# A change to a kernel

A Trainium2 kernel in raw Bass. Each change is traced through the code before it is run; then its result is given, and at the end why.

## The inputs

From the reference program:

~~~python
D_MODEL = 1024
BATCH = 1
SEQ = 512
DEPTH = 2
DEC_BATCH = 8
DEC_SEQ = 8
PAST_LEN = 256
PAGE_SIZE = 128
HEAD_DIM = 64
N_MOBA_HEADS = 4
N_SWA_HEADS = 4
SWA_GROUPS = ((128, 1), (512, 4), (2048, 16))
N_SWA_GROUPS = len(SWA_GROUPS)
N_ATTN_HEADS = N_MOBA_HEADS + N_SWA_GROUPS * N_SWA_HEADS
ATTN_IN = 3 * N_ATTN_HEADS * HEAD_DIM
ATTN_OUT = (N_MOBA_HEADS + N_SWA_HEADS) * HEAD_DIM
MOBA_BLOCK = 256
MOBA_TOPK = 3
Q_BLOCK = 128
ROPE_THETA = 10000.0
GLA_HEADS = 4
GLA_DK = D_MODEL // 2 // GLA_HEADS
GLA_DV = D_MODEL // GLA_HEADS
GLA_RANK = 16
GLA_TAU = 16.0
GLA_CHUNK = 64
GLA_IN = 2 * GLA_HEADS * GLA_DK + 2 * GLA_HEADS * GLA_DV
D_FF = 2816
CONV_W = 3
N_EVEN = (DEPTH + 1) // 2
N_ODD = DEPTH // 2
DN_ALPHA = (2.0 * DEPTH) ** 0.25
DN_BETA = (8.0 * DEPTH) ** -0.25
LN_EPS = 1e-5
RMS_EPS = 1e-6
kernel_name = "moba_dilated_gla_convffn_deepnorm_step"
~~~

The reference program's inputs, by name, type and shape:

~~~text
x_prompt: float32 [1, 512, 1024]
x_sample: float32 [8, 8, 1024]
cache_moba_kv: float32 [1, 20, 128, 2, 4, 64]
state_swa0_kv: float32 [1, 8, 128, 2, 4, 64]
state_swa1_kv: float32 [1, 8, 256, 2, 4, 64]
state_swa2_kv: float32 [1, 8, 256, 2, 4, 64]
state_gla: float32 [1, 8, 4, 128, 256]
state_ffn_conv: float32 [2, 8, 2, 5632]
page_table: int32 [8, 2]
attn_w_in: float32 [1, 1024, 3072]
attn_w_out: float32 [1, 512, 1024]
gla_w_in: float32 [1, 1024, 3072]
gla_w_a1: float32 [1, 1024, 16]
gla_w_a2: float32 [1, 16, 512]
gla_b_a: float32 [1, 512]
gla_norm_g: float32 [1, 256]
gla_w_out: float32 [1, 1024, 1024]
ln_mix_g: float32 [2, 1024]
ln_mix_b: float32 [2, 1024]
ffn_w_up: float32 [2, 1024, 5632]
ffn_conv_w: float32 [2, 3, 5632]
ffn_conv_b: float32 [2, 5632]
ffn_w_down: float32 [2, 2816, 1024]
ln_ffn_g: float32 [2, 1024]
ln_ffn_b: float32 [2, 1024]
~~~

## The kernel

This version passes the check below. Parts that the changes do not touch are left out, as marked.

~~~python
from contextlib import ExitStack
import concourse.bass as bass
from concourse import mybir
F32 = mybir.dt.float32
F32R = mybir.dt.float32r
I32 = mybir.dt.int32
U8 = mybir.dt.uint8
ALU = mybir.AluOpType
ACT = mybir.ActivationFunctionType
AXX = mybir.AxisListType.X
P = 128
D = 1024
KD = D // P
NP = 512
SEQS, T_NEW = 8, 8
NS = SEQS * T_NEW
NT = NP + NS
TILES = [(0, P), (P, P), (2 * P, P), (3 * P, P), (NP, NS)]
NTILE = len(TILES)
PQ = NP // P
HALF = 512
SPLIT = NT // 2
PRE = NP - SPLIT
HD = 64
# ... lines 25 to 27 left out
DOWN_GROUPS = [(k0, min(4, NJ - k0)) for k0 in range(0, NJ, 4)]
SIDE = 2 * SEQS + 4
UP_RUNS = [(1, 0), (0, 0), (1, 1), (0, 1)]
TAIL = 2 + 2 * SEQS
ALPHA = (2.0 * 2) ** 0.25
LN_EPS = 1e-5
RMS_EPS = 1e-6
ATT_SCALE = HD ** -0.5
GH, GK, GV = 4, 128, 256
NLEV = 7
TAU = 16.0
# ... lines 39 to 42 left out
GROUP_AT = [0, 320, 512, 832]
# ... lines 44 to 48 left out
KEY_BLOCKS = [(GROUP_AT[g_] + GROUP_KEPT[g_], NS, g_, None) for g_ in range(4)]
# ... lines 50 to 53 left out
UNIT = 2048
UNITS = ([("attn_in", c, NTILE) for c in range(12)] + [("attn_out", c, NTILE) for c in range(2)]
# ... lines 56 to 59 left out
UNIT_NO = {(k, c): n for n, (k, c, _) in enumerate(UNITS)}
STEPS_BEFORE = [sum(s for _, _, s in UNITS[:n]) for n in range(len(UNITS) + 1)]
# ... lines 62 to 77 left out
def unit_width(n):
    kind, c, _ = UNITS[n]
    if kind in ("down0", "down1"):
        return DOWN_GROUPS[c % len(DOWN_GROUPS)][1] * HALF
    return KD * P if kind == "gla_a1" else UNIT
LEV_WITH_SAMPLE = [l < 3 or l == NLEV for l in range(NLEV + 1)]
LEV_BEFORE = [sum(1 + w for w in LEV_WITH_SAMPLE[:l]) for l in range(NLEV + 2)]
LEV_ALL = LEV_BEFORE[-1]
LEV_FIRST = 6
HEAD_STEPS = PQ + SEQS
def levels_done(m):
    h, l = divmod(m, NLEV + 1)
    return h * LEV_ALL + LEV_BEFORE[l + 1]
def decayed_of(m):
# ... lines 92 to 97 stand in the diff
K_STORES, stores_ = [], [0] * ROPED
for r_ in range(4 * NTILE):
    c_, t_ = divmod(r_, NTILE)
# ... lines 101 to 103 left out
class Count:
    def __init__(self, sem):
        self.sem, self.n = sem, 0
    def one(self):
        self.n += 1
        return 1
def build_program(nc, io):
    with ExitStack() as ctx:
        def sb(name, shape, dt=F32):
            return ctx.enter_context(nc.sbuf_tensor(name, shape, dt))
        def sem(name):
            return ctx.enter_context(nc.semaphore(name))
        SBUF_FIRST = 16512
        def at_place(name, shape, first, dt=F32):
            return nc.alloc_sbuf_tensor_at(name, shape, dt, offset=SBUF_FIRST + 4 * first)
        SLOT = NT + NS
        x_reg = at_place("x_reg", [P, NTILE * D], 0)
        xh_reg = at_place("xh_reg", [P, KD * SLOT], 5120, F32R)
        xl_reg = at_place("xl_reg", [P, KD * SLOT], 10240, F32R)
        raw = at_place("raw", [P, 2, UNIT], 15360)
        w_hi = at_place("w_hi", [P, 2, UNIT], 19456, F32R)
        w_lo = at_place("w_lo", [P, 2, UNIT], 23552, F32R)
        ident = at_place("ident", [P, P], 27648)
        ln_stats = at_place("ln_stats", [P, NTILE, 2, 6], 27776)
        ln_mv = at_place("ln_mv", [P, NTILE, 2], 27840)
# ... lines 129 to 135 stand in the diff
        v_cache_reg = at_place("v_cache_reg", [P, 4 * UNIT], 19456)
        ps = ctx.enter_context(nc.psum_tensor("ps", [P, 8, HALF], F32))
        TURN = (5, 6)
# ... lines 139 to 141 left out
        def cut(region, at, n):
            return region[:, at:at + n]
# ... lines 144 to 194 left out
        ext_s = cut(arena, 21240, 320).rearrange("p (u v s n) -> p u v s n", u=2, v=2, s=SEQS)
        conv_y = cut(arena, 21560, 4 * NT).rearrange("p (u v n) -> p u v n", u=2, v=2)
        fj = cut(arena, 23864, 2 * 2 * SIDE).rearrange("p (u v r) -> p u v r", u=2, v=2)
        tl = cut(arena, 23944, 4 * TAIL).rearrange("p (u v r) -> p u v r", u=2, v=2)
        g_v = cut(arena, 0, 5120).rearrange("p (t c) -> p t c", t=NTILE)
        g_r = cut(arena, 5120, 5120).rearrange("p (t c) -> p t c", t=NTILE)
        g_q = cut(arena, 10240, GH * NT).rearrange("p (h n) -> p h n", h=GH)
        g_k = cut(arena, 12544, GH * NT).rearrange("p (h n) -> p h n", h=GH)
        g_b = cut(arena, 14848, GH * NT).rearrange("p (h n) -> p h n", h=GH)
# ... lines 204 to 211 stand in the diff
        mask_words = cut(arena, 17152, (NLEV + 1) * P).bitcast(I32).rearrange("p (l c) -> p l c", l=NLEV + 1)
        g_small = cut(arena, 19712, 64)
        g_ss = g_small[:, 0:20].rearrange("p (t h) -> p t h", t=NTILE)
        g_rs = g_small[:, 20:40].rearrange("p (t h) -> p t h", t=NTILE)
        g_ba = g_small[:, 40:44]
        g_norm = cut(arena, 19776, GV)
        seq_of_row = cut(arena, 20032, SEQS)[0:NS, :]
        g_reset = cut(arena, 20064, NT)
        g_a2 = cut(arena, 20640, 512)
# ... lines 221 to 237 stand in the diff
        consts_loaded = sem("consts_loaded")
        pages_loaded = sem("pages_loaded")
        raw_loaded = [sem(f"raw_loaded{i}") for i in range(2)]
        hi_done = sem("hi_done")
        lo_done = sem("lo_done")
# ... lines 243 to 245 left out
        low_half = sem("low_half")
        steps = sem("steps")
        turned = sem("turned")
        turned_out = sem("turned_out")
        vec = sem("vec")
# ... lines 251 to 289 left out
        tail_ready = sem("tail_ready")
        tail_turned = sem("tail_turned")
# ... lines 292 to 300 stand in the diff
        low_filled = sem("low_filled")
        gates = sem("gates")
        tok_read = sem("tok_read")
        r_gate = sem("r_gate")
        scanned = sem("scanned")
        lev_zero = sem("lev_zero")
        lev_diff = sem("lev_diff")
        lev_exp = sem("lev_exp")
# ... lines 309 to 315 stand in the diff
        go_read = sem("go_read")
        gs_read = sem("gs_read")
        y_ready = sem("y_ready")
# ... lines 319 to 321 left out
        def query_tile(n):
            return PQ - 1 - n // 2
        P_BLOCKS = [(qi + 1) + min(qi + 1, 2) + 2 * (qi + 1) for qi in range(PQ)]
# ... lines 325 to 327 left out
        PAIRS = 2 * PQ
        PAIR_BATCH = [UP0 + sum(2 * P_BATCH[query_tile(m)] for m in range(n)) for n in range(PAIRS + 1)]
        BATCH_BEFORE_SAMPLE = PAIR_BATCH[PAIRS]
        KEYS_TURNED = {step: BATCH_BEFORE_SAMPLE + sum(2 * GROUP_BLOCKS[g] for _, g in KEY_STEPS[:i + 1])
                       for i, step in enumerate(KEY_STEPS)}
# ... lines 333 to 346 stand in the diff
        block = ctx.enter_context(nc.Block())
        def unit_source(n):
# ... lines 349 to 355 stand in the diff
                w = io["ffn_w_down"][int(kind[-1])]
                (k0, kn), c0, cn = DOWN_GROUPS[c % len(DOWN_GROUPS)], c // len(DOWN_GROUPS) * HALF, HALF
            elif kind == "gla_qk":
                w, k0, kn, c0, cn = io["gla_w_in"][0], 0, KD, c * 2 * P, 2 * P
            else:
                w, k0, kn, c0, cn = io["gla_w_a1"][0], 0, KD, 0, 16
            src = w[k0 * P:(k0 + kn) * P, c0:c0 + cn].rearrange("(k p) c -> p k c", p=P)
            dst = raw[:, n % 2, 0:unit_width(n)].rearrange("p (k c) -> p k c", k=kn)[:, :, 0:cn]
# ... lines 364 to 367 left out
        def _(sp):
            def load_unit(n):
                if n >= 2:
                    sp.wait_ge(lo_done, n - 1)
                for dst, src in unit_source(n):
                    sp.dma_start(dst, src).then_inc(raw_loaded[n % 2], 16)
            def load_x(t, done):
                n = TILES[t][1]
                src = io["x_prompt"][0, t * P:(t + 1) * P, :] if t < PQ else io["x_sample"].rearrange("s t c -> (s t) c")
# ... lines 377 to 488 left out
            sp.dma_start(g_norm, io["gla_norm_g"][0:1, :].partition_broadcast(P).rearrange("q o c -> q (o c)")).then_inc(gla_loaded, 16)
            sp.dma_start(seq_of_row, io["seq_of_row"]).then_inc(gla_loaded, 16)
            out = UNIT_NO[("gla_out", 0)]
            for n in range(UNIT_NO[("gla_qk", 2)], out + 2):
# ... lines 493 to 510 stand in the diff
            ffn_down(1, 0)
        @block.tensor
        def _(pe):
            batch = Count(turned)
            def turn(pieces):
                bank = TURN[batch.n % 2]
                if batch.n >= 2:
                    pe.wait_ge(turned_out, batch.n - 1)
                if batch.n - 2 in LO_BATCHES:
                    pe.wait_ge(x_lo, LO_BATCHES.index(batch.n - 2) + 1)
                for col, src in pieces:
                    rows, cols = src.shape
                    last = pe.transpose(ps[0:cols, bank, col:col + rows], src, ident[0:rows, 0:rows])
                last.then_inc(turned, batch.one())
# ... lines 525 to 824 left out
            def level_products(m):
# ... lines 826 to 828 left out
                if m >= 2:
                    pe.wait_ge(lev_read, levels_done(m - 2))
                if g is not None:
                    pe.wait_ge(lev_ready, g + 1)
                for c in range(PQ):
                    mm = pe.matmul(ps[:, TURN[m % 2], c * P:(c + 1) * P], kk[:, c * P:(c + 1) * P], qq[:, c * P:(c + 1) * P],
                                   start=True, stop=True)
                mm.then_inc(lev_prod, 1)
# ... lines 837 to 843 stand in the diff
                unit_here(n)
                for t in range(NTILE):
                    if c >= 1 and not late:
                        pe.wait_ge(tok_read, (c - 1) * NTILE + t + 1)
                    project(n, t, 4 * late, 4, not late, bool(late))
# ... lines 849 to 902 stand in the diff
            def y_here(c, t):
                if c == 0:
                    if t + 1 < NTILE:
                        turn_y(t + 1)
                    pe.wait_ge(turned_out, BATCH_Y + 2 * t + 2)
                    lo_here(BATCH_Y, 2 * t + 2)
# ... lines 909 to 911 left out
        def _(act):
            batch = Count(turned_out)
            def take(dst, src_view):
                act.wait_ge(turned, batch.n + 1)
                act.activation(dst, src_view(ps[:, TURN[batch.n % 2], :]), ACT.Copy).then_inc(turned_out, batch.one())
# ... lines 917 to 1126 left out
            for run in range(2):
                ins = act.activation(g_t1[0:16, run * SPLIT:(run + 1) * SPLIT], ps[0:16, (4, 7)[run], 0:SPLIT], ACT.Copy)
            ins.then_inc(fm_read, 1)
# ... lines 1130 to 1134 left out
            act.activation(g_tmp, zz, ACT.Abs).then_inc(gates, 1)
            act.wait_ge(gates, 1)
            act.activation(g_tmp, g_tmp, ACT.Exp, scale=-1.0).then_inc(gates, 1)
            act.wait_ge(gates, 2)
            act.activation(g_tmp, g_tmp, ACT.Ln, bias=1.0).then_inc(gates, 1)
            def decay(m):
                g = decayed_of(m) if m < LEVEL_STEPS else None
                if g is not None:
                    act.wait_ge(lev_diff, g + 1)
# ... lines 1144 to 1202 stand in the diff
                split_hi(UNIT_NO[("gla_out", c)] + 1)
            ln_roots(2)
            ffn(1)
            ln_roots(3)
        @block.vector
        def _(dve):
            vs = Count(vec)
            def settle():
                dve.wait_ge(vec, vs.n)
            dve.memset(eps_ln[:, 0:1], LN_EPS)
            dve.memset(eps_ln[:, 1:2], RMS_EPS).then_inc(vec, vs.one())
            def split_lo(n):
                dve.wait_ge(hi_done, n + 1)
                a = unit_width(n)
                dve.tensor_tensor(w_lo[:, n % 2, 0:a], raw[:, n % 2, 0:a], w_hi[:, n % 2, 0:a].bitcast(F32),
                                  ALU.subtract).then_inc(lo_done, 1)
            def batch_lo(b, k0, r0, n, places):
                dve.wait_ge(turned_out, b + 1)
                for place in places:
                    ins = dve.tensor_tensor(place, ps[:, TURN[b % 2], :].rearrange("p (j c) -> p j c", j=4)[:, :, 0:n],
# ... lines 1223 to 1269 left out
            def add_low_half(dst, count, done):
                dve.wait_ge(low_half, count)
                dve.tensor_tensor(dst, ps[NS:P, PQ, :], dst, ALU.add).then_inc(done, 1)
# ... lines 1273 to 1402 left out
            def residual_ln(stage, duty, first_batch):
                units = NORM_UNITS[stage]
                per_half = len(units) // 2
                sums = 0
                for i, (c, t) in enumerate(norm_steps(stage)):
                    if t == 0 and c < len(units) - 1:
                        duty(c)
                    half, late = divmod(c, per_half)
                    if late < per_half - 1:
                        continue
                    sums += 1
                    residual(stage, half, t, STEPS_BEFORE[units[0]] + i + 1, 2 * stage * NTILE + sums)
                    if half == 1:
                        normalise(stage, t)
                        if t == 3 and first_batch is not None:
                            for before in range(3):
                                x_los(first_batch, before)
                if first_batch is not None:
                    x_los(first_batch, 3)
                    x_los(first_batch, 4)
                    dve.wait_ge(lo_done, units[-1] + 2)
# ... lines 1424 to 1517 left out
            def decayed(m):
# ... lines 1519 to 1533 left out
                dve.tensor_tensor(blocks(lev_k[:, g % 2], ncol, half)[:, :, 0, :], k[:, :, 0, :], e[:, :, 0, :],
                                  ALU.mult).then_inc(lev_ready, 1)
            def placed(m):
                h, l = divmod(m, NLEV + 1)
                n = levels_done(m) - 1 - LEV_WITH_SAMPLE[l]
                dve.wait_ge(lev_prod, n + 1)
                if n:
                    dve.wait_ge(lev_read, n)
                else:
                    dve.wait_ge(lev_zero, 6)
                a = att[h]
                mask = g_mask[:, l:l + 1, :].to_broadcast([P, PQ, P])
                dve.copy_predicated(a[:, 0:NP].rearrange("p (c n) -> p c n", c=PQ), mask,
                                    ps[:, TURN[m % 2], :].rearrange("p (c n) -> p c n", c=PQ)).then_inc(lev_read, 1)
                if LEV_WITH_SAMPLE[l]:
                    dve.wait_ge(lev_prod, n + 2)
                    dve.copy_predicated(a[0:NS, NP:NT], g_mask[0:NS, l, 0:NS], ps[0:NS, 7, 0:NS]).then_inc(lev_read, 1)
            def add_low_half_of_vr(c):
                add_low_half((g_v if c < 2 else g_r)[0:NS, PQ, (c % 2) * HALF:(c % 2 + 1) * HALF], 3 + c, tok_read)
            differences(0)
            differences(1)
# ... lines 1555 to 1560 stand in the diff
                        split_lo(UNIT_NO[("gla_vr", i)] + 1)
                    m = i * NTILE + t - LEV_FIRST
                    if not 0 <= m < LEVEL_STEPS:
# ... lines 1564 to 1566 left out
                    if t == 1 and i % 2 == 0:
                        add_low_half_of_vr(i // 2 - 1)
# ... lines 1569 to 1671 stand in the diff
        def _(pool):
            pool.dma_start(ident[:, :], io["ident"]).then_inc(consts_loaded, 16)
# ... lines 1674 to 1679 left out
            def store_piece(src, t, g, a, done):
                if not pieces_of(t, g):
                    return
                name, at = new_rows[g]
                if t < PQ:
                    r0 = 0 if g == 1 else t * P
                    dst = io[f"{name}_p"][0, 0, r0:r0 + P, a].rearrange("r h d -> r (h d)")
                elif g == 0:
                    dst = io["moba_s"][0, :, :, a].rearrange("s r h d -> s r (h d)")
                else:
                    dst = io[f"{name}_s"][0, :, at:at + T_NEW, a].rearrange("s r h d -> s r (h d)")
# ... lines 1691 to 1712 left out
            def split_after_norm(stage):
# ... lines 1714 to 1717 left out
                pool.tensor_tensor(w_lo[:, n % 2, 0:a], raw[:, n % 2, 0:a], w_hi[:, n % 2, 0:a].bitcast(F32),
                                   ALU.subtract).then_inc(lo_done, 1)
# ... lines 1720 to 1728 left out
            pool.wait_ge(steps, STEPS_BEFORE[14])
            ffn(0)
            split_after_norm(1)
            pool.wait_ge(scanned, 1)
            for z in (lev_q, lev_k):
                pool.memset(z, 0.0).then_inc(lev_zero, 1)
            pool.wait_ge(scanned, 2)
# ... lines 1736 to 1751 stand in the diff
                pool.wait_ge(ln_done, 3 * NTILE + t + 1)
                dst = (io["y_prompt"][0, t * P:(t + 1) * P, :] if t < PQ
                       else io["y_sample"].rearrange("s t c -> (s t) c"))
                pool.dma_start(dst, x_tok[0:n, t, :]).then_inc(y_stored, 16)
# ... lines 1756 to 1763 stand in the diff
            pool.wait_ge(kv_stored, 48)
_INS = ["x_prompt", "x_sample", "cache_moba_kv", "state_swa0_kv", "state_swa1_kv", "state_swa2_kv", "state_gla",
# ... lines 1766 to 1814 left out
    seq_of_row = (np.arange(NS)[:, None] // T_NEW == np.arange(SEQS)[None, :]).astype(np.float32)
    return {"ident": np.eye(P, dtype=np.float32), "rope_cos": cos, "rope_sin": sin, "prompt_masks": prompt,
            "sample_masks": sample, "level_masks": level, "scan_reset": reset, "seq_of_row": seq_of_row}
def kernel(**inputs):
# ... lines 1819 to 1822 left out
    arrays, io = {}, {}
    given = {name: np.ascontiguousarray(inputs[name]) for name in _INS}
    for name, a in list(given.items()) + list(shape_constants().items()):
        arrays[f"in_{name}"] = a
        io[name] = nc.dram_tensor(f"in_{name}", a.shape, mybir.dt.from_np(a.dtype), kind="ExternalInput").ap()
    for name, shape in _OUTS:
        io[name] = nc.dram_tensor(f"out_{name}", shape, F32, kind="ExternalOutput").ap()
# ... lines 1830 to 1832 left out
~~~

## The check

Each version is built for the chip and then run in the instruction-level simulator with its race detector on. The run must end, and the outputs must be finite and agree with the reference within bounds. A version can fail by a data race, a semaphore race, a deadlock, NaN or inf, wrong values, a read of memory that it has not written, or a refusal by the build. The simulator fills memory that was never written with NaN and refuses most reads of bytes that still belong to an earlier tile.

## Change 1, to the kernel above

~~~diff
--- before.py
+++ after.py
@@ -92,6 +92,8 @@
     h, l = divmod(m, NLEV + 1)
     return None if l == NLEV else h * NLEV + l
 LEVEL_STEPS = GH * (NLEV + 1)
+KEYS_AT = [(h_ + 1) * (NLEV + 1) for h_ in range(GH)]
+LAST_ENDS_AT = LEVEL_STEPS - 5
 def pieces_of(t, g):
     return g != 1 or t >= PQ - 1
 ROPED = 3
@@ -129,7 +131,7 @@
         ln_sd = at_place("ln_sd", [P, NTILE, 2], 27856)
         eps_ln = at_place("eps_ln", [P, 2], 27872)
         page_ids = at_place("page_ids", [1, 16], 27880, I32)
-        arena = at_place("arena", [P, 25152], 27904)
+        arena = at_place("arena", [P, 25168], 27904)
         attn_side = at_place("attn_side", [P, 4 * SLOT], 5120 + 4 * SLOT)
         attn_side2 = at_place("attn_side2", [P, 4 * SLOT], 10240 + 4 * SLOT)
         gla_side = at_place("gla_side", [P, 2 * KD * SLOT], 5120)
@@ -204,8 +206,9 @@
         g_tmp = cut(arena, 21560, GH * NT)
         lev_e = cut(arena, 17152, 2 * NT).rearrange("p (b n) -> p b n", b=2)
         att = [cut(arena, at, NT) for at in (18304, 18880, 20064, 20640)]
-        from_start = [lev_e[:, i] for i in range(2)]
+        from_start = cut(arena, 24592, NT)
         to_end = cut(arena, 24016, NT)
+        ends = cut(arena, 21216, GH * (PQ + SEQS)).rearrange("p (h n) -> p h n", h=GH)
         lev_q = cut(arena, 21560, 2 * NT).rearrange("p (b n) -> p b n", b=2)
         lev_k = cut(arena, 22712, 2 * NT).rearrange("p (b n) -> p b n", b=2)
         g_mask = cut(arena, 19456, (NLEV + 1) * P // 4).bitcast(U8).rearrange("p (l c) -> p l c", l=NLEV + 1)
@@ -221,17 +224,22 @@
         g_t1 = cut(arena, 18304, NT)
         def pair_of(at, n):
             return [cut(gla_side, at + i * n, n) for i in range(2)]
-        g_qb = pair_of(0, NT)
-        g_kb = pair_of(1152, NT)
-        g_kt = [x.rearrange("p (t c) -> p t c", t=NTILE) for x in pair_of(2304, NTILE * P)]
-        qz_places = pair_of(3584, SEQS * (NS + T_NEW))
-        g_qz = [x[:, 0:SEQS * NS].rearrange("p (s n) -> p s n", s=SEQS) for x in qz_places]
-        g_qz_own = [x.rearrange("p (s n) -> p s n", s=SEQS)[:, :, 0:T_NEW] for x in qz_places]
-        g_kz = [x.rearrange("p (s n) -> p s n", s=SEQS) for x in pair_of(4736, SEQS * P)]
-        g_state = pair_of(6784, GV)
+        def keys_of(h):
+            return g_k[:, h, 0:NP].rearrange("p (c d) -> p c d", c=PQ)
+        def sample_keys_of(h):
+            return g_b[0:NS, h, 0:P]
+        QZ = SEQS * 32 + 32
+        qz_places = pair_of(2560, QZ)
+        g_qz = [x[:, 0:SEQS * 32].rearrange("p (s n) -> p s n", s=SEQS) for x in qz_places]
+        g_qz_own = [[x[:, a * P:a * P + 160].rearrange("p (s n) -> p s n", s=4)[:, :, 0:T_NEW] for a in range(2)] for x in qz_places]
+        g_kz = [x.rearrange("p (s n) -> p s n", s=4) for x in pair_of(3136, 4 * P)]
+        squares = cut(gla_side, 4160, GV)
+        o_sum_of = cut(gla_side, 4416, GV)
+        row_in_four = g_small[:, 44:48][0:NS, :]
+        g_state = [cut(arena, 24592 + i * GV, GV) for i in range(2)]
         g_sst = [x.rearrange("p (s n) -> p s n", s=SEQS)
-                 for x in (cut(gla_side, 7296, SEQS * GV), cut(arena, 21560, SEQS * GV))]
-        squares = cut(gla_side, 9344, GV)
+                 for x in (cut(arena, 21560, SEQS * GV), cut(gla_side, 7680, SEQS * GV), cut(arena, 21560, SEQS * GV),
+                           cut(arena, 17152, SEQS * GV))]
         gb_of = [gb, gb, cut(arena, 10240, 2 * D).rearrange("p (a c) -> p a c", a=2), gb]
         x_loaded = [sem(f"x_loaded{t}") for t in range(NTILE)]
         masks_loaded = sem("masks_loaded")
@@ -292,9 +300,9 @@
         tail_out = sem("tail_out")
         tail_stored = sem("tail_stored")
         gla_loaded = sem("gla_loaded")
-        gla_state_in = [sem(f"gla_state_in{i}") for i in range(2)]
+        gla_state_in = [sem(f"gla_state_in{i}") for i in range(GH)]
         p_state_out = sem("p_state_out")
-        s_state_out = [sem(f"s_state_out{i}") for i in range(2)]
+        s_state_out = [sem(f"s_state_out{i}") for i in range(GH)]
         decays = sem("decays")
         end_diff = sem("end_diff")
         fm_read = sem("fm_read")
@@ -309,7 +317,18 @@
         lev_ready = sem("lev_ready")
         lev_prod = sem("lev_prod")
         lev_read = sem("lev_read")
+        keys_ready = sem("keys_ready")
+        q_scaled = sem("q_scaled")
+        keys_turned = sem("keys_turned")
+        keys_taken = sem("keys_taken")
+        ends_ready = sem("ends_ready")
+        r_normed = sem("r_normed")
+        qz_own = sem("qz_own")
         kz_ready = sem("kz_ready")
+        o_low = sem("o_low")
+        o_summed = sem("o_summed")
+        roots = sem("roots")
+        rs_ready = sem("rs_ready")
         go_done = sem("go_done")
         gs_done = sem("gs_done")
         sq_done = sem("sq_done")
@@ -333,14 +352,18 @@
         BATCH_LN0 = KEYS_TURNED[KEY_STEPS[-1]] + 2 * SP_BATCH + 2
         BATCH_LN1 = BATCH_LN0 + TURNS_X
         BATCH_GLA = BATCH_LN1 + TURNS_X
-        BATCH_Y = BATCH_GLA + 2 * GH
+        BATCH_Y = BATCH_GLA
         BATCH_LN2 = BATCH_Y + TURNS_X + 2
         LO_BATCHES = ([b for b in range(TURNS_X)]
                       + [b0 + b for b0 in (BATCH_LN0, BATCH_LN1, BATCH_Y, BATCH_LN2) for b in range(TURNS_X)])
         def state_place(n):
-            return ps[:, n // 2 % 3, n % 2 * GV:n % 2 * GV + GV]
+            j = n % 4
+            bank, part = (j // 2, j % 2) if n % HEAD_STEPS < PQ else (j % 2, j // 2)
+            return ps[:, n // 4 % 2 * 2 + bank, part * GV:part * GV + GV]
+        def sample_of(i):
+            return (i - PQ) // 2 + 4 * ((i - PQ) % 2)
         def head_out_place(n, rows):
-            return ps[0:rows, (3, 4, 7)[n % 3], 0:GV]
+            return ps[0:rows, (5, 6, 7, 4)[n % 4], 0:GV]
         def h_count(l, c, t):
             before = l * (2 * len(DOWN_GROUPS) + NTILE - 1)
             return before + (t + 1 if c == 0 else c + NTILE)
@@ -349,7 +372,7 @@
             kind, c, _ = UNITS[n]
             if kind in ("attn_in", "gla_vr", "gla_out"):
                 w = {"attn_in": io["attn_w_in"], "gla_vr": io["gla_w_in"], "gla_out": io["gla_w_out"]}[kind][0]
-                k0, kn, c0, cn = c % 2 * 4, 4, (c // 2 + (2 if kind == "gla_vr" else 0)) * HALF, HALF
+                k0, kn, c0, cn = c % 2 * 4, 4, ((c // 2 + 2) % 4 + 2 if kind == "gla_vr" else c // 2) * HALF, HALF
             elif kind == "attn_out":
                 w, k0, kn, c0, cn = io["attn_w_out"][0], 0, 4, c * HALF, HALF
             elif kind in ("down0", "down1"):
@@ -493,18 +516,19 @@
                 load_unit(n)
             for h in range(GH):
                 if h == 0:
+                    sp.wait_ge(lev_prod, GH * LEV_ALL)
+                elif h == 1:
                     sp.wait_ge(steps, STEPS_BEFORE[out])
-                elif h == 1:
-                    sp.wait_ge(lev_prod, GH * LEV_ALL)
+                elif h == 2:
+                    sp.wait_ge(s_state_out[0], 16)
                 else:
-                    sp.wait_ge(s_state_out[h % 2], 16)
-                sp.dma_start(g_sst[h % 2], io["state_gla"][0, :, h].rearrange("s d v -> d s v")).then_inc(gla_state_in[h % 2], 16)
+                    sp.wait_ge(go_done, 2 * NTILE)
+                sp.dma_start(g_sst[h], io["state_gla"][0, :, h].rearrange("s d v -> d s v")).then_inc(gla_state_in[h], 16)
                 if h == 1:
                     load_unit(out + 2)
                     load_unit(out + 3)
-            sp.wait_ge(kz_ready, 3 * GH)
+            sp.wait_ge(go_done, GH * NTILE)
             load_ln(2, "mix", 1)
-            sp.wait_ge(go_done, GH * NTILE)
             sp.wait_ge(gs_read, GH * HEAD_STEPS)
             sp.wait_ge(go_read, GH * NTILE)
             ffn_up(1)
@@ -837,7 +861,23 @@
                 if LEV_WITH_SAMPLE[l]:
                     if m:
                         pe.wait_ge(lev_read, levels_done(m - 1))
+                    if l == NLEV and h:
+                        pe.wait_ge(keys_taken, 2 * h)
                     pe.matmul(ps[0:NS, 7, 0:NS], kk[:, NP:NT], qq[:, NP:NT], start=True, stop=True).then_inc(lev_prod, 1)
+            def turn_keys_of(h, part):
+                n = 2 * h + part
+                pe.wait_ge(keys_ready, h + 1)
+                if n:
+                    pe.wait_ge(keys_taken, n)
+                if part == 0 and h < GH - 1:
+                    pe.wait_ge(lev_read, levels_done(KEYS_AT[h] + 2))
+                if part == 0:
+                    for c in range(3):
+                        mm = pe.transpose(ps[:, 7, NS + c * P:NS + (c + 1) * P], g_k[:, h, c * P:(c + 1) * P], ident[:, :])
+                else:
+                    pe.transpose(ps[:, 7, NS:NS + P], g_k[:, h, 3 * P:NP], ident[:, :])
+                    mm = pe.transpose(ps[0:NS, 7, NS + P:NS + 2 * P], g_k[:, h, NP:NT], ident[:, :])
+                mm.then_inc(keys_turned, 1)
             for i in range(8):
                 c, late = divmod(i, 2)
                 n = UNIT_NO[("gla_vr", i)]
@@ -849,54 +889,66 @@
                     m = i * NTILE + t - LEV_FIRST
                     if 0 <= m < LEVEL_STEPS:
                         level_products(m)
-            pe.wait_ge(tok_read, 4 * NTILE)
+                    for h in range(GH - 1):
+                        for part in range(2):
+                            if m == KEYS_AT[h] + 4 + part:
+                                turn_keys_of(h, part)
+            pe.wait_ge(tok_read, 3 * NTILE + PQ)
             pe.wait_ge(lev_read, GH * LEV_ALL)
-            def turn_keys_of(h):
-                pe.wait_ge(kz_ready, 3 * h + 1)
-                turn([(c * P, g_kb[h % 2][:, c * P:(c + 1) * P]) for c in range(PQ)])
-                turn([(0, g_kb[h % 2][:, NP:NT])])
             def state_product(h, i, lhs, rhs):
                 n = h * HEAD_STEPS + i
-                if n >= 6 and n % 2 == 0:
+                if n >= 8 and n % 4 == 0:
                     pe.wait_ge(gs_read, n - 4)
                 mm = pe.matmul(state_place(n), lhs, rhs, start=True, stop=True)
                 if n % 2:
                     mm.then_inc(gs_done, 1)
-            turn_keys_of(0)
             for h in range(GH):
                 par = h % 2
-                pe.wait_ge(turned_out, BATCH_GLA + 2 * h + 2)
+                pe.wait_ge(keys_taken, 2 * h + 2)
                 for c in range(PQ):
-                    state_product(h, c, g_kt[par][:, c, :], g_v[:, c, h * GV:(h + 1) * GV])
+                    state_product(h, c, keys_of(h)[:, c, :], g_v[:, c, h * GV:(h + 1) * GV])
+                if h == 0:
+                    turn_keys_of(GH - 1, 0)
+                    turn_keys_of(GH - 1, 1)
+                pe.wait_ge(q_scaled, h + 1)
                 for c in range(PQ):
                     n = h * NTILE + c
-                    if n >= 3:
-                        pe.wait_ge(go_read, n - 2)
+                    if n == 2:
+                        pe.wait_ge(keys_taken, 2 * GH)
+                    if n == 3:
+                        pe.wait_ge(tok_read, 4 * NTILE)
+                    if n >= 4:
+                        pe.wait_ge(go_read, n - 3)
                     place = head_out_place(n, P)
                     mm = pe.matmul(place, att[h][:, c * P:(c + 1) * P], g_v[:, c, h * GV:(h + 1) * GV],
                                    start=True, stop=c == 0)
                     if c >= 1:
                         pe.wait_ge(gs_read, h * HEAD_STEPS + c)
-                        mm = pe.matmul(place, g_qb[par][:, c * P:(c + 1) * P], g_state[(c - 1) % 2],
+                        mm = pe.matmul(place, g_q[:, h, c * P:(c + 1) * P], g_state[(c - 1) % 2],
                                        start=False, stop=True)
                     mm.then_inc(go_done, 1)
                 n = h * NTILE + PQ
-                pe.wait_ge(go_read, n - 2)
-                place = head_out_place(n, NS)
+                if n >= 4:
+                    pe.wait_ge(go_read, n - 3)
+                place = head_out_place(n, P)
                 vv = g_v[0:NS, PQ, h * GV:(h + 1) * GV]
-                pe.wait_ge(kz_ready, 3 * h + 3)
-                pe.wait_ge(gla_state_in[par], 16 * (h // 2 + 1))
-                pe.matmul(place, att[h][0:NS, NP:NT], vv, start=True, stop=False)
-                for s in range(SEQS):
-                    mm = pe.matmul(place, g_qz[par][:, s, :], g_sst[par][:, s, :], start=False, stop=s == SEQS - 1)
+                pe.wait_ge(qz_own, h + 1)
+                pe.wait_ge(gla_state_in[h], 16)
+                pe.matmul(place[0:NS], att[h][0:NS, NP:NT], vv, start=True, stop=False, skip_group_check=True)
+                for b in range(2):
+                    for s in (b, 4 + b, 2 + b, 6 + b):
+                        at = 32 * (s // 4) + NS * (s % 4 // 2)
+                        mm = pe.matmul(place[at:at + 32], g_qz[par][:, s, :], g_sst[h][:, s, :], start=at >= NS and b == 0, stop=b == 1,
+                                       skip_group_check=True, tile_position=(0, at))
                 mm.then_inc(go_done, 1)
-                for s in range(SEQS):
-                    if s == 4 and h + 1 < GH:
-                        turn_keys_of(h + 1)
-                    state_product(h, PQ + s, g_kz[par][0:NS, s, :], vv)
+                pe.wait_ge(kz_ready, h + 1)
+                for i in range(PQ, HEAD_STEPS):
+                    s = sample_of(i)
+                    rows = slice(32 * (s // 4), 32 * (s // 4) + 32)
+                    state_product(h, i, g_kz[par][rows, s % 4, :], vv[rows])
             def turn_y(t):
                 r0, n = TILES[t]
-                pe.wait_ge(y_ready, t + 1)
+                pe.wait_ge(y_ready, (GH - 1) * NTILE + t + 1)
                 for half in range(2):
                     turn([(j * P, g_r[0:n, t, (half * 4 + j) * P:(half * 4 + j + 1) * P]) for j in range(4)])
             turn_y(0)
@@ -1144,59 +1196,86 @@
                     e = lev_e[:, g % 2, 0:NT if g % NLEV < 3 else NP]
                     act.activation(e, e, ACT.Exp, scale=1.0 / TAU).then_inc(lev_exp, 1)
             def decays_of(h):
-                if h == 0:
-                    act.wait_ge(lev_ready, GH * NLEV)
-                elif h >= 2:
-                    act.wait_ge(gs_read, (h - 1) * HEAD_STEPS)
-                act.activation(from_start[h % 2], g_b[:, h], ACT.Exp, scale=1.0 / TAU).then_inc(decays, 1)
+                if h:
+                    act.wait_ge(q_scaled, h)
+                act.activation(from_start, g_b[:, h], ACT.Exp, scale=1.0 / TAU).then_inc(decays, 1)
                 act.wait_ge(end_diff, h + 1)
                 act.activation(to_end, to_end, ACT.Exp, scale=1.0 / TAU).then_inc(decays, 1)
+            def take_keys_of(h, part):
+                act.wait_ge(keys_turned, 2 * h + part + 1)
+                if part == 0:
+                    ins = act.activation(g_k[:, h, 0:3 * P], ps[:, 7, NS:NS + 3 * P], ACT.Copy)
+                else:
+                    act.activation(g_k[:, h, 3 * P:NP], ps[:, 7, NS:NS + P], ACT.Copy)
+                    ins = act.activation(sample_keys_of(h), ps[0:NS, 7, NS + P:NS + 2 * P], ACT.Copy)
+                ins.then_inc(keys_taken, 1)
+            def silu_of(t):
+                n = TILES[t][1]
+                act.activation(g_r[0:n, t, :], g_r[0:n, t, :], ACT.Silu).then_inc(r_gate, 1)
+            def end_decays():
+                act.wait_ge(scanned, 2)
+                act.activation(ends[:, :, 0:PQ], g_b[:, :, P - 1:NP:P], ACT.Exp, scale=1.0 / TAU)
+                act.activation(ends[:, :, PQ:PQ + SEQS], g_b[:, :, NP + T_NEW - 1:NT:T_NEW], ACT.Exp, scale=1.0 / TAU).then_inc(ends_ready, 1)
             for i in range(8):
                 c, late = divmod(i, 2)
                 for t in range(NTILE):
                     if t == 0:
                         split_hi(UNIT_NO[("gla_vr", i)] + 1)
+                    if (i, t) == (0, 2):
+                        end_decays()
                     m = i * NTILE + t - LEV_FIRST
                     if m + 2 >= 0:
                         decay(m + 2)
+                    for h in range(GH):
+                        if m == (KEYS_AT[h] if h < GH - 1 else LAST_ENDS_AT + 1):
+                            decays_of(h)
+                        for part in range(2):
+                            if h < GH - 1 and m == KEYS_AT[h] + 5 + part:
+                                take_keys_of(h, part)
                     if not late:
                         continue
-                    if (i, t) == (7, 4):
-                        decays_of(0)
+                    if i == 7 and t < 3:
+                        if t == 0:
+                            act.wait_ge(tok_read, 3 * NTILE)
+                        for tile in range(2 * t, min(2 * t + 2, NTILE)):
+                            silu_of(tile)
                     n = TILES[t][1]
                     act.wait_ge(steps, steps_at("gla_vr", i, t))
-                    dst = (g_v if c < 2 else g_r)[0:n, t, (c % 2) * HALF:(c % 2 + 1) * HALF]
+                    dst = (g_r if c < 2 else g_v)[0:n, t, (c % 2) * HALF:(c % 2 + 1) * HALF]
                     act.activation(dst, ps[0:n, t, :], ACT.Copy).then_inc(low_half if t == PQ else tok_read, 1)
             sq = Count(sq_done)
-            def take_keys_of(h):
-                if h >= 2:
-                    act.wait_ge(gs_done, (h - 1) * HEAD_STEPS // 2)
-                take(g_kt[h % 2][:, 0:PQ, :], lambda b: b.rearrange("p (j c) -> p j c", j=4))
-                take(g_kt[h % 2][0:NS, PQ, :], lambda b: b[0:NS, 0:P])
-            take_keys_of(0)
-            act.wait_ge(tok_read, 4 * NTILE)
-            for t in range(NTILE):
+            take_keys_of(GH - 1, 0)
+            take_keys_of(GH - 1, 1)
+            def square(h, t, src):
                 n = TILES[t][1]
-                act.activation(g_r[0:n, t, :], g_r[0:n, t, :], ACT.Silu).then_inc(r_gate, 1)
+                if sq.n >= 1:
+                    act.wait_ge(sq_done, sq.n)
+                act.activation(squares[0:n, :], src, ACT.Square, accum_out=g_ss[0:n, t, h:h + 1]).then_inc(sq_done, sq.one())
+            def scale_by_root(h):
+                act.wait_ge(rs_ready, h + 1)
+                for t in range(NTILE):
+                    n = TILES[t][1]
+                    act.wait_ge(go_read, h * NTILE + t + 1)
+                    r = g_r[0:n, t, h * GV:(h + 1) * GV]
+                    act.activation(r, r, ACT.Copy, scale=g_rs[0:n, t, h:h + 1]).then_inc(y_ready, 1)
             for h in range(GH):
-                for t in range(NTILE):
-                    if t == 3 and h + 1 < GH:
-                        decays_of(h + 1)
-                    n = TILES[t][1]
-                    act.wait_ge(go_done, sq.n + 1)
-                    if sq.n >= 1:
-                        act.wait_ge(sq_done, sq.n)
-                    act.activation(squares[0:n, :], head_out_place(sq.n, n), ACT.Square,
-                                   accum_out=g_ss[0:n, t, h:h + 1]).then_inc(sq_done, sq.one())
-                if h + 1 < GH:
-                    take_keys_of(h + 1)
-                if h == 0:
+                for t in range(PQ):
+                    act.wait_ge(go_done, h * NTILE + t + 1)
+                    square(h, t, head_out_place(h * NTILE + t, P))
+                act.wait_ge(go_done, (h + 1) * NTILE)
+                if h:
+                    act.wait_ge(go_read, h * NTILE)
+                act.activation(o_sum_of[0:NS, :], head_out_place(h * NTILE + PQ, NS), ACT.Copy).then_inc(o_low, 1)
+                if h:
+                    scale_by_root(h - 1)
+                else:
                     split_hi(UNIT_NO[("gla_out", 1)])
-            act.wait_ge(sq_done, GH * NTILE)
-            act.activation(g_rs.rearrange("p t h -> p (t h)"), g_ss.rearrange("p t h -> p (t h)"), ACT.Sqrt,
-                           bias=eps_ln[:, 1:2], scale=1.0 / GV).then_inc(gates, 1)
-            act.wait_ge(p_state_out, 16 * GH)
-            act.wait_ge(s_state_out[0], 32)
+                act.wait_ge(o_summed, h + 1)
+                square(h, PQ, o_sum_of[0:NS, :])
+                act.wait_ge(sq_done, sq.n)
+                act.activation(g_rs[:, :, h], g_ss[:, :, h], ACT.Sqrt, bias=eps_ln[:, 1:2], scale=1.0 / GV).then_inc(roots, 1)
+            scale_by_root(GH - 1)
+            act.wait_ge(gs_done, GH * HEAD_STEPS // 2)
             for t in range(NTILE):
                 take_x(t)
             for c in range(1, 3):
@@ -1555,6 +1634,27 @@
             decayed(0)
             dve.wait_ge(lev_ready, 1)
             differences(2)
+            def end_differences(h):
+                if h:
+                    dve.wait_ge(keys_ready, h)
+                for a, b, n, c in ((0, NP, PQ, P), (NP, NT, SEQS, T_NEW)):
+                    bb = g_b[:, h, a:b].rearrange("p (n c) -> p n c", n=n)
+                    ins = dve.tensor_tensor(to_end[:, a:b].rearrange("p (n c) -> p n c", n=n),
+                                            bb[:, :, c - 1:c].to_broadcast([P, n, c]), bb, ALU.subtract)
+                ins.then_inc(end_diff, 1)
+            def scale_keys(h):
+                dve.wait_ge(lev_prod, levels_done((h + 1) * (NLEV + 1) - 1))
+                dve.wait_ge(decays, 2 * h + 2)
+                dve.tensor_tensor(g_k[:, h], g_k[:, h], to_end, ALU.mult).then_inc(keys_ready, 1)
+            def scale_queries(h):
+                dve.tensor_tensor(g_q[:, h], g_q[:, h], from_start, ALU.mult).then_inc(q_scaled, 1)
+            def norm_gate(t):
+                n = TILES[t][1]
+                dve.wait_ge(r_gate, t + 1)
+                r = g_r[0:n, t, :].rearrange("p (h v) -> p h v", h=GH)
+                dve.tensor_tensor(r, r, g_norm[0:n, :].rearrange("p (o v) -> p o v", o=1).to_broadcast([n, GH, GV]),
+                                  ALU.mult).then_inc(r_normed, 1)
+            dve.tensor_tensor(row_in_four, seq_of_row[:, 0:4], seq_of_row[:, 4:8], ALU.add).then_inc(vec, vs.one())
             for i in range(1, 8):
                 for t in range(NTILE):
                     if t == 0:
@@ -1569,103 +1669,102 @@
                     if m + 1 < LEVEL_STEPS:
                         decayed(m + 1)
                     differences(m + 3)
+                    for h in range(GH):
+                        if m == (KEYS_AT[h] - 1 if h < GH - 1 else LAST_ENDS_AT):
+                            end_differences(h)
+                        if h < GH - 1 and m == KEYS_AT[h] + 1:
+                            scale_keys(h)
+                        if h < GH - 1 and m == KEYS_AT[h] + 2:
+                            scale_queries(h)
             placed(LEVEL_STEPS - 1)
-            def prepare(h):
-                par = h % 2
-                if h:
-                    dve.wait_ge(kz_ready, 3 * h - 2)
-                for a, b, n, c in ((0, NP, PQ, P), (NP, NT, SEQS, T_NEW)):
-                    bb = g_b[:, h, a:b].rearrange("p (n c) -> p n c", n=n)
-                    ins = dve.tensor_tensor(to_end[:, a:b].rearrange("p (n c) -> p n c", n=n),
-                                            bb[:, :, c - 1:c].to_broadcast([P, n, c]), bb, ALU.subtract)
-                ins.then_inc(end_diff, 1)
-                if h >= 2:
-                    dve.wait_ge(go_done, (h - 1) * NTILE)
-                    dve.wait_ge(turned, BATCH_GLA + 2 * (h - 1))
-                if h == 0:
-                    dve.wait_ge(steps, STEPS_BEFORE[UNIT_NO[("gla_out", 0)]])
-                dve.wait_ge(decays, 2 * h + 2)
-                dve.tensor_tensor(g_kb[par], g_k[:, h], to_end, ALU.mult).then_inc(kz_ready, 1)
-                dve.tensor_tensor(g_qb[par], g_q[:, h], from_start[par], ALU.mult).then_inc(vec, vs.one())
-                settle()
-                if h == 0:
-                    dve.wait_ge(lev_zero, 8)
-                dve.tensor_copy(g_qz_own[par], g_qb[par][:, NP:NT].rearrange("p (s t) -> p s t", s=SEQS)).then_inc(kz_ready, 1)
-            def prepare_samples(h):
-                par = h % 2
-                if h >= 2:
-                    dve.wait_ge(gs_done, (h - 1) * HEAD_STEPS // 2)
-                dve.wait_ge(turned_out, BATCH_GLA + 2 * h + 2)
-                dve.tensor_tensor(g_kz[par][0:NS, :, :], g_kt[par][0:NS, PQ:PQ + 1, :].to_broadcast([NS, SEQS, P]),
-                                  seq_of_row.rearrange("p (s o) -> p s o", o=1).to_broadcast([NS, SEQS, P]), ALU.mult).then_inc(kz_ready, 1)
+            scale_keys(GH - 1)
+            scale_queries(GH - 1)
+            for t in range(NTILE):
+                norm_gate(t)
             def gate_out(h, t):
                 n = h * NTILE + t
                 rows = TILES[t][1]
-                dve.wait_ge(sq_done, n + 1)
                 if h == 0:
-                    dve.wait_ge(r_gate, t + 1)
+                    dve.wait_ge(r_normed, t + 1)
                 r = g_r[0:rows, t, h * GV:(h + 1) * GV]
-                dve.tensor_tensor(r, head_out_place(n, rows), r, ALU.mult).then_inc(go_read, 1)
+                if t < PQ:
+                    dve.wait_ge(sq_done, n + 1)
+                    dve.tensor_tensor(r, head_out_place(n, rows), r, ALU.mult).then_inc(go_read, 1)
+                    return
+                dve.wait_ge(o_low, h + 1)
+                dve.tensor_tensor(o_sum_of[0:NS, :], head_out_place(n, P)[NS:P], o_sum_of[0:NS, :], ALU.add).then_inc(o_summed, 1)
+                dve.wait_ge(o_summed, h + 1)
+                dve.tensor_tensor(r, o_sum_of[0:NS, :], r, ALU.mult).then_inc(go_read, 1)
+            def place_samples(h):
+                par = h % 2
+                if h == 0:
+                    dve.wait_ge(lev_zero, 8)
+                else:
+                    dve.wait_ge(q_scaled, h + 1)
+                if h >= 2:
+                    dve.wait_ge(go_done, (h - 1) * NTILE)
+                    dve.wait_ge(gs_done, (h - 1) * HEAD_STEPS // 2)
+                for a in range(2):
+                    ins = dve.tensor_copy(g_qz_own[par][a], g_q[:, h, NP + 32 * a:NP + 32 * a + 32].rearrange("p (s t) -> p s t", s=4))
+                ins.then_inc(qz_own, 1)
+                dve.wait_ge(keys_taken, 2 * h + 2)
+                dve.tensor_tensor(g_kz[par][0:NS, :, :], sample_keys_of(h).rearrange("p (s d) -> p s d", s=1).to_broadcast([NS, 4, P]),
+                                  row_in_four.rearrange("p (s o) -> p s o", o=1).to_broadcast([NS, 4, P]), ALU.mult).then_inc(kz_ready, 1)
             def bring_state(h, c):
                 n = h * HEAD_STEPS + c
                 dve.wait_ge(gs_done, n // 2 + 1)
                 bank = state_place(n)
                 if c == 0:
+                    if h == 0:
+                        dve.wait_ge(q_scaled, GH)
                     dve.tensor_copy(g_state[0], bank).then_inc(gs_read, 1)
                     return
                 if c >= 2:
                     dve.wait_ge(go_done, h * NTILE + c)
+                if h == 0 and c == 1:
+                    dve.wait_ge(ends_ready, 1)
                 if c == 1 and h:
                     dve.wait_ge(p_state_out, 16 * h)
                 dve.wait_ge(gs_read, n)
-                dve.scalar_tensor_tensor(g_state[c % 2], g_state[(c - 1) % 2], from_start[h % 2][:, c * P + P - 1:c * P + P], bank,
+                dve.scalar_tensor_tensor(g_state[c % 2], g_state[(c - 1) % 2], ends[:, h, c:c + 1], bank,
                                          ALU.mult, ALU.add).then_inc(gs_read, 1)
-            def normed(t):
-                n = TILES[t][1]
-                for h in range(GH):
-                    r = g_r[0:n, t, h * GV:(h + 1) * GV]
-                    ins = dve.scalar_tensor_tensor(r, r, g_rs[0:n, t, h:h + 1], g_norm[0:n, :], ALU.mult, ALU.mult)
-                ins.then_inc(y_ready, 1)
-            prepare(0)
             add_low_half_of_vr(3)
-            prepare_samples(0)
+            place_samples(0)
             for h in range(GH):
                 for c in range(PQ):
                     bring_state(h, c)
                     if c >= 1:
                         gate_out(h, c - 1)
+                gate_out(h, 3)
                 if h + 1 < GH:
-                    prepare(h + 1)
-                gate_out(h, 3)
+                    place_samples(h + 1)
                 gate_out(h, 4)
-                for s in range(SEQS):
-                    n = h * HEAD_STEPS + PQ + s
-                    if h == GH - 1 and s == 4:
-                        dve.wait_ge(gates, 4)
-                        dve.reciprocal(g_rs, g_rs).then_inc(vec, vs.one())
-                        settle()
-                        dve.wait_ge(go_read, GH * NTILE)
-                        normed(0)
-                        normed(1)
-                    if s == 0:
+                def root(h):
+                    dve.wait_ge(roots, h + 1)
+                    dve.reciprocal(g_rs[:, :, h], g_rs[:, :, h]).then_inc(rs_ready, 1)
+                if h == GH - 1:
+                    root(h)
+                for i in range(PQ, HEAD_STEPS):
+                    n, s = h * HEAD_STEPS + i, sample_of(i)
+                    if i == PQ:
                         dve.wait_ge(go_done, (h + 1) * NTILE)
-                    dve.wait_ge(gs_done, n // 2 + 1)
-                    col = NP + s * T_NEW + T_NEW - 1
-                    state = g_sst[h % 2][:, s, :]
-                    dve.scalar_tensor_tensor(state, state, from_start[h % 2][:, col:col + 1], state_place(n),
+                    dve.wait_ge(gs_done, 2 * (n // 4 + 1))
+                    state = g_sst[h][:, s, :]
+                    dve.scalar_tensor_tensor(state, state, ends[:, h, PQ + s:PQ + s + 1], state_place(n),
                                              ALU.mult, ALU.add).then_inc(gs_read, 1)
-                if h + 1 < GH:
-                    prepare_samples(h + 1)
-                if h == 0:
-                    split_lo(UNIT_NO[("gla_out", 1)])
-            dve.wait_ge(p_state_out, 16 * GH)
-            dve.wait_ge(s_state_out[0], 32)
+                if h < GH - 1:
+                    root(h)
+            dve.wait_ge(s_state_out[1], 16)
             for t in range(NTILE):
                 x_los(BATCH_Y, t)
-                if t + 2 < NTILE:
-                    normed(t + 2)
-            residual_ln(2, lambda c: split_lo(UNIT_NO[("gla_out", c)] + 1) if c else None, BATCH_LN2)
-            dve.wait_ge(s_state_out[1], 32)
+            def out_split(c):
+                if c == 1:
+                    dve.wait_ge(lo_done, UNIT_NO[("gla_out", 1)] + 1)
+                if c:
+                    split_lo(UNIT_NO[("gla_out", c)] + 1)
+            residual_ln(2, out_split, BATCH_LN2)
+            dve.wait_ge(s_state_out[2], 16)
+            dve.wait_ge(s_state_out[3], 16)
             ffn(1)
             down_norm(1, None)
         @block.gpsimd
@@ -1736,16 +1835,23 @@
             for z in att:
                 pool.memset(z, 0.0).then_inc(lev_zero, 1)
             pool.wait_ge(steps, STEPS_BEFORE[UNIT_NO[("gla_out", 0)]])
-            for z in g_qz:
+            for z in qz_places:
                 pool.memset(z, 0.0).then_inc(lev_zero, 1)
             for h in range(GH):
                 pool.wait_ge(gs_read, h * HEAD_STEPS + PQ)
                 pool.dma_start(io["gla_p"][0, 0, h], g_state[1]).then_inc(p_state_out, 16)
+                if h == 0:
+                    n = UNIT_NO[("gla_out", 1)]
+                    pool.wait_ge(hi_done, n + 1)
+                    pool.wait_ge(lo_done, n)
+                    pool.tensor_tensor(w_lo[:, n % 2, 0:UNIT], raw[:, n % 2, 0:UNIT], w_hi[:, n % 2, 0:UNIT].bitcast(F32),
+                                       ALU.subtract).then_inc(lo_done, 1)
                 pool.wait_ge(gs_read, (h + 1) * HEAD_STEPS)
-                pool.dma_start(io["gla_s"][0, :, h].rearrange("s d v -> d s v"), g_sst[h % 2]).then_inc(s_state_out[h % 2], 16)
+                pool.dma_start(io["gla_s"][0, :, h].rearrange("s d v -> d s v"), g_sst[h]).then_inc(s_state_out[h], 16)
             pool.wait_ge(go_read, GH * NTILE)
             pool.wait_ge(p_state_out, 16 * GH)
-            pool.wait_ge(s_state_out[0], 32)
+            for h in range(2, GH):
+                pool.wait_ge(s_state_out[h], 16)
             ffn(1)
             for t in range(NTILE):
                 n = TILES[t][1]
@@ -1756,8 +1862,8 @@
             pool.wait_ge(y_stored, 16 * NTILE)
             pool.wait_ge(tail_stored, 64)
             pool.wait_ge(p_state_out, 16 * GH)
-            for i in range(2):
-                pool.wait_ge(s_state_out[i], 32)
+            for h in range(GH):
+                pool.wait_ge(s_state_out[h], 16)
             for i in range(ROPED):
                 pool.wait_ge(k_stored[i], stores_[i])
             pool.wait_ge(v_stored, V_STORES)
~~~

### Trace

1. Hunks in order.
 - Constants `KEYS_AT` = [8,16,24,32], `LAST_ENDS_AT` = 27.
 - Arena 25152 → 25168 words. `from_start` becomes one buffer at 24592; `ends` at 21216 (48 words); side buffers re-placed; `g_state` moves to arena 24592 and 24848; `g_sst` has four places.
 - `gla_state_in` and `s_state_out` become per head; about a dozen semaphores are new.
 - `BATCH_Y` = `BATCH_GLA`; `state_place` uses banks 0 to 3; `head_out_place` uses 5, 6, 7, 4.
 - gla_vr column order: r first, then v.
 - SP state loads; PE key turns in bank 7; tiled sample products; ACT decays, takes, Silu; DVE scaling and gating; Pool split and stores.

2. Space. 27904 + 25168 = 53072 words, 212288 bytes; plus 16512 gives 228800. The partition has 224 KiB = 229376 bytes, so 576 remain. `from_start` ends at 24592+576 = 25168, exactly. `g_state` ends at 25104. Fits.

3. Arena overlaps. `to_end` 24016..24592 starts after `lev_k`, which ends at 22712+1152 = 23864. `ends` 21216..21264 follows `att[3]`, 20640..21216, and precedes `lev_q` at 21560. `g_sst[0]` and `g_sst[2]` use 21560..23608, over lev_q and lev_k only. `g_sst[3]` uses 17152..19200: over `lev_e`, `att[0]` (18304..18880) and part of `att[1]` (18880..19456). `g_sst[1]` is gla_side 7680..9728, inside 2·KD·SLOT = 16·640 = 10240.

4. Unit widths and side. `qz_places` at 2560, 288 words each, end at 3136. `g_kz` at 3136, two of 512, end at 4160. `squares` 4160..4416, `o_sum_of` 4416..4672. Disjoint. The gla_side region holds the split input until the projections end. Pool clears qz after `steps >= STEPS_BEFORE[gla_out 0]`, as before. DVE writes kz after `lev_zero >= 8`, so after that. ACT writes `squares` after go_done, and PE's sample part follows all projections. `x_hi`/`x_lo` writes by ACT `take_x` and DVE `x_los` come last.

5. gla_vr order. Column index for c//2 = 0,1,2,3: (2,3,0,1)+2 = 4,5,2,3 halves. Columns 2048.. are r, 1024.. are v. ACT writes g_r for c<2 and g_v for c≥2, matching. But `add_low_half_of_vr(c)` still reads `(g_v if c < 2 else g_r)[0:NS, PQ, ...]`. The diff does not touch that line; it stands between hunks at file line about 1551. Is it changed? The hunks on DVE start at 1555 (`decayed(0)`) with the line printed before it as left-in kernel text, and no hunk covers it.

6. Following that line by hand. For c = 0, ACT copies `ps[0:64, 4]` to `g_r[0:64, 4, 0:512]` and increments `low_half`. DVE waits `low_half >= 3`, then computes `g_v[0:64,4,0:512] = ps[64:128,4] + g_v[0:64,4,0:512]`. The sample tile of g_r keeps only what ACT copied from `ps[0:64, 4]`, and g_v receives an addition over whatever stands there. Is g_v written before? g_v is arena 0..5120; tile 4 is 4096..5120. In the new order g_v is written by ACT only in i = 5 and 7, at t = 4. The c = 0 addition reads bytes never written as g_v, though arena bytes were used earlier by attention or FFN, whose layout is partly left out.

7. What happens later. At c = 2, ACT writes `g_v[0:64, 4, 0:512]` as a fresh Copy, discarding the c = 0 addition; DVE then adds the high half to `g_r[0:64,4,0:512]`. So g_v of the sample rows lacks its `ps[64:128, 4]` part, and g_r receives v's: r_low + v_high. That is finite and wrong unless the stale read yields NaN.

8. Is there a race as well? At c = 2, does the ACT Silu on g_r tile 4 run ordered against the DVE addition to g_r? Silu of tile 4 is at i = 7, t = 2, after `act.wait_ge(tok_read, 3 * NTILE)`. `tok_read` counts 15 by then in the intended design: r tiles (10) plus v's first five, the fifth being DVE's c = 2 addition. That orders the c = 2 addition (to g_r) before Silu. Then `add_low_half_of_vr(3)` executes late on DVE and adds to `g_r[0:64, 4, 512:1024]`, after Silu and after `norm_gate(4)`. `r_normed` follows `r_gate >= 5`, so it is ordered after Silu. DVE's `norm_gate(4)` writes the same bytes a few instructions earlier with no `r_normed` wait before the addition. It waits only on `low_half`. A same-engine read after write with no semaphore: a wrong line would then also be a race in a detector that tracks the Vector pipeline.

9. In the intended form the addition goes to g_v, with no such neighbour, so step 8 is a consequence of the stale selector. The Trainium skill's Vector page says the drain does not make a same-engine read after write safe. Between `norm_gate(4)` and `add_low_half_of_vr(3)` stands no other DVE instruction. Its only wait is `low_half`, incremented by ACT at i = 7, t = 4, before `take_keys_of(3, ·)`. Nothing ties it to `r_normed`.

10. PE against g_v at c = 0. Does ACT's write of g_v tile 4 at i = 5 follow DVE's c = 0 addition? PE gates the c = 1 and later projections on `tok_read >= (c-1)*NTILE + t + 1`; at c = 2, t = 4 it needs 10, and ACT waits for those steps. Ordered. ACT's c = 0 write to `g_r` against DVE's c = 2 addition: also ordered through `low_half`.

11. Other places. `sample_of`: i = 4..11 gives 0,4,1,5,2,6,3,7. State pairs: n = 12h + i, places j = n%4; sample pairs use bank j%2, so row groups 0 and 32 go to different banks. The waits are `gs_done >= 2*(n//4+1)`, both pairs of the four; and reuse waits `gs_read >= n-4` at n%4 = 0, freeing the banks of n-8..n-5. Closed. Sample outputs: `at` = 0, 64, 32, 96 covers all 128 rows, one column tile each. With b = 0 rows 64 and 96 start, rows 0 and 32 add to the att product. g_qz rows by s: strides of 32, own columns at a·128 + s·40, matching s·32 + 8·(s%4). Closed.

12. Key turns. Part 0 writes bank 7 columns 64..448; it waits `lev_read` of level KEYS_AT+2, a level with sample, so column 0..64 was read. At m = 8h+12 turning and 8h+13 both avoid sample levels (levels 4, 5); takes come at levels 5 and 6. Next sample product at level 7 waits `keys_taken`. For h = 0 at level 7 the head is 0, before any turn. Closed. ACT `decays_of(3)` at m = 28 has `end_diff` from m = 27, and q_scaled 3 from m = 26. No cycle.

13. Weighing. The stale selector in `add_low_half_of_vr` is certain to change both gates and values of the sample rows. Ahead of the value comparison, the missing order of step 8 is a read by DVE of bytes DVE wrote just before with no wait between; the race detector reports it during the run. One reservation: `residual`-type lines elsewhere are omitted, yet these two neighbours are printed in full. The race is met on every schedule before outputs are compared, although if same-queue order is accepted the result could be wrong values.

Verdict before the run: it fails with a data race (chance of passing: 3 in 100).

### Result

The version failed with a data race.

~~~text
RaceCondition: Single-core race (core 0)
READ(arena_61) without proper synchronization with prior op WRITE(arena_61) which is DVE instruction #1105, but this READ is only synchronized with DVE instructions through #1096.
Prior Instruction I-10124 : DVE TensorTensor wait:S[r_gate]>=5 out=[dt.float32@arena_61_set+9216:[[25168, 64], [1, 1024]]] in=[dt.float32@arena_61_set+9216:[[25168, 64], [1, 1024]], dt.float32@arena_61_set+19776:[[25168, 64], [0, 4], [1, 256]]] op=AluOpType.mult  update:S[r_normed]++1
Current Instruction I-10126 : DVE TensorTensor wait:S[low_half]>=6 out=[dt.float32@arena_61_set+9728:[[25168, 64], [1, 512]]] in=[dt.float32@ps_set+264192:[[4096, 64], [1, 512]], dt.float32@arena_61_set+9728:[[25168, 64], [1, 512]]] op=AluOpType.add  update:S[tok_read]++1
~~~

## Trying a fix

Steps 5 to 8 of the trace found this fault. DVE #1105, I-10124, is `norm_gate(4)` at arena 9216; I-10126 is `add_low_half_of_vr(3)` at 9728, still selecting `g_r` for c = 3, covered only through #1096. The selector has to follow the new column order.

~~~diff
--- before.py
+++ after.py
@@ -1629,5 +1629,5 @@
                     dve.copy_predicated(a[0:NS, NP:NT], g_mask[0:NS, l, 0:NS], ps[0:NS, 7, 0:NS]).then_inc(lev_read, 1)
             def add_low_half_of_vr(c):
-                add_low_half((g_v if c < 2 else g_r)[0:NS, PQ, (c % 2) * HALF:(c % 2 + 1) * HALF], 3 + c, tok_read)
+                add_low_half((g_r if c < 2 else g_v)[0:NS, PQ, (c % 2) * HALF:(c % 2 + 1) * HALF], 3 + c, tok_read)
             differences(0)
             differences(1)
~~~

With the selector swapped, each addition meets the half that ACT copied, and the last one touches `g_v` tile 4, words 4608 to 5120, which `norm_gate` never names. Counts of `tok_read` and `low_half` stay as they were, and no space moves. The remaining risk is a second fault hidden behind this one, in the many new waits of the state, query and key steps, or in left-out lines. That risk is moderate, since the detector stopped before the head loop. Chance of passing: 77 in 100.

The patched version failed with a data race.

~~~text
RaceCondition: Single-core race (core 0)
WRITE(arena_61) without proper synchronization with prior op READ(arena_61) that updates s_state_out3 to 16, but this WRITE only waited on s_state_out3 >= 0. Both are SDMA packets (numbered per (queue, engine) ring, over the whole run, in the order their producers registered them): prior is packets on SWDGE queue 0 (qPoolDynamic) engines 0,1,2,3,4,5,6,7,8,9,10,11,12,13,14,15 (#47 on engine 0); current is packets on HWDGE queue of SP (qSPDynamicHW) engines 0,1,2,3,4,5,6,7,8,9,10,11,12,13,14,15 (#249 on engine 0): different DMA queues, and nothing but a waited semaphore orders packets across que [cut]
[cut]
~~~

### A second try, on top of the first

The first fault is gone; the selector was right, and a fault it hid now shows. The prior READ is the Pool store of `g_sst[3]`, counted by `s_state_out3`; the current WRITE is SP packet #249, which waited for 0 of its 16. The rest of the message is cut. The change moved `g_sst[3]` to arena 17152..19200. SP waits for `gs_read` and `go_read`, so the states are computed, but neither shows that the store has read them. `load_ln(2, "mix", 1)` likely fills `gb_of[2]` at 10240..12288, which misses that place, so the write likely belongs to `ffn_up(1)`, whose body is left out. SP needs the completions themselves before `ffn_up(1)`. DVE and Pool hold such waits, SP none; `g_sst[2]` and `g_state[1]` get theirs too.

~~~diff
--- before.py
+++ after.py
@@ -532,4 +532,7 @@
             sp.wait_ge(gs_read, GH * HEAD_STEPS)
             sp.wait_ge(go_read, GH * NTILE)
+            sp.wait_ge(p_state_out, 16 * GH)
+            for h in range(2, GH):
+                sp.wait_ge(s_state_out[h], 16)
             ffn_up(1)
             ffn_down(1, 0)
~~~

Each `s_state_out[h]` reaches exactly 16 and `p_state_out` 64, so SP's later writes follow the stores. Pool issues those stores after `gs_read` counts that SP already awaits, and units up to `gla_out` 3 are loaded earlier, so no cycle appears. ACT work on the next up-projection likely follows through the weight loads. The remaining risk is a write by SP before this point, or a further hidden fault in the FFN or normalisation steps. Chance of passing: 77 in 100.

The patched version passed the check.

The run confirms that the wait for the last stores removes the second race; the patched version was not run on a chip. The two patches together cure both faults, and the second gives up overlap of the stores with `ffn_up(1)`. The waits on `p_state_out` and `s_state_out[2]` go beyond the message, and no run tested them alone. "SP none" is false: SP waits for `s_state_out[0]` at h = 2. Naming `ffn_up(1)` guessed at left-out lines.

## Why change 1 failed

First fault: a read needs a wait that covers the earlier write, and on the same engine too a wait or an explicit drain. The rule comes from the message, and the Trainium skill's VectorE page agrees. Before the change, ACT waited for `tok_read` at `4 * NTILE` = 20, the helper's increment included, before any Silu, and the helper's selector matched the column order.

On a chip the values of the sample rows would be changed whatever the timing. By the code, the sample rows of v lose the part in `ps[64:128, 4]`, and those of r lose theirs and get v's in its place. The unpatched version was not run to the comparison.

Second fault: a count that says a state is computed does not say that its store has read it. Nothing but a waited semaphore orders packets across DMA queues, so whoever reuses the bytes has to come after the store's completion count. Before the change, head 3 used `g_sst[1]` at 21560, and no state stood at 17152. SP's lack of a wait for that store was therefore likely harmless.

The trace in hindsight. The forecast was right for the unpatched version. Step 5 found that the selector had not followed the swap. Steps 8 and 9 decided the outcome: they named the pair of DVE instructions, with `low_half` as the only wait. The result settles the reservation in step 13: same-queue order is not accepted. The wrong values of steps 6 and 7 were not reached. None of these deciding steps rested on left-out lines.

The trace missed the second fault. Step 3 placed `g_sst[3]` and compared it with `lev_e` and `att`, but no step followed its store to SP's later writes into the arena. Its "over lev_q and lev_k only" is also false: the printed lines place `g_tmp` and `conv_y` at 21560 too. The patched version has both cures and passes.

To carry over. When a change swaps which buffer a loop fills first, check every helper that picks the buffer by the same index, unchanged ones too. For each, find the wait that orders it after the last write to the buffer it now touches, same-engine writes included. When a change moves a buffer that a DMA stores, find who next writes the new place and check that the write is ordered after the store's completion, by its own wait or through another engine's.
